# A change to a kernel

A Trainium2 kernel in raw Bass. Each change is traced through the code before it is run; then its result is given, and at the end why.

## The inputs

From the reference program:

~~~python
D_MODEL = 2048
BATCH = 1
SEQ = 512
DEPTH = 1
HEAD_DIM = 64
N_Q_HEADS = 16
N_KV_HEADS = 4
Q_PER_KV = N_Q_HEADS // N_KV_HEADS
ATTN_WIDTH = N_Q_HEADS * HEAD_DIM
KV_WIDTH = N_KV_HEADS * HEAD_DIM
WINDOW = 128
BLOCK = 128
ROPE_THETA = 500000.0
ROT_DIM = HEAD_DIM // 4
CONV_WIDTH = D_MODEL // 2
CONV_K = 3
N_MEM = 256
X_HEADS = 4
X_HEAD_DIM = 128
X_WIDTH = X_HEADS * X_HEAD_DIM
D_FF = -(-8 * D_MODEL // (3 * 256)) * 256
IN_SIZES = (ATTN_WIDTH, KV_WIDTH, KV_WIDTH, CONV_WIDTH, CONV_WIDTH, CONV_WIDTH, D_MODEL, D_MODEL)
IN_WIDTH = sum(IN_SIZES)
EPS = 1e-6
kernel_name = "hybrid_swa_sink_shortconv_gated_merge"
_drawn_inputs = setup_inputs
def setup_inputs(seed: int = 0) -> dict:
    key = jax.random.key(seed)
    ks = jax.random.split(key, 20)
    f32 = jnp.float32
    def nrm(k, shape, scale):
        return jax.random.normal(k, shape, f32) * scale
    L, D = DEPTH, D_MODEL
    return {
        "x": nrm(ks[0], (BATCH, SEQ, D), 1.0),
        "mem": nrm(ks[1], (BATCH, N_MEM, D), 1.0),
        "g_mix": 1.0 + nrm(ks[2], (L, D), 0.02),
        "w_in": nrm(ks[3], (L, D, IN_WIDTH), D ** -0.5),
        "conv_w": nrm(ks[4], (L, CONV_K, CONV_WIDTH), CONV_K ** -0.5),
        "sinks": nrm(ks[5], (L, N_Q_HEADS), 0.5),
        "w_attn_o": nrm(ks[6], (L, ATTN_WIDTH, D), ATTN_WIDTH ** -0.5),
        "w_conv_o": nrm(ks[7], (L, CONV_WIDTH, D), CONV_WIDTH ** -0.5),
        "w_out": nrm(ks[8], (L, D, D), D ** -0.5),
        "g_xattn": 1.0 + nrm(ks[9], (L, D), 0.02),
        "g_mem": 1.0 + nrm(ks[10], (L, D), 0.02),
        "w_xq": nrm(ks[11], (L, D, X_WIDTH), D ** -0.5),
        "w_xkv": nrm(ks[12], (L, D, 2 * X_WIDTH), D ** -0.5),
        "w_xo": nrm(ks[13], (L, X_WIDTH, D), X_WIDTH ** -0.5),
        "g_ffn": 1.0 + nrm(ks[14], (L, D), 0.02),
        "w_gate_up": nrm(ks[15], (L, D, 2 * D_FF), D ** -0.5),
        "w_down": nrm(ks[16], (L, D_FF, D), D_FF ** -0.5),
        "g_final": 1.0 + nrm(ks[17], (D,), 0.02),
    }
def setup_inputs(seed=0):
    import zlib
    import numpy as np
    out = dict(_drawn_inputs(seed))
    spreads = {}
    factors = {'g_mix': 2.914,
     'sinks': 64.0,
     'g_xattn': 8.0,
     'g_mem': 8.0,
     'g_ffn': 14.119,
     'g_final': 7.987}
    for name, (base, spread) in spreads.items():
        noise = np.random.default_rng([zlib.crc32(name.encode()), seed]).standard_normal(out[name].shape)
        drawn = base * np.exp(spread * noise) if base else spread * noise
        out[name] = __import__('jax').numpy.asarray(drawn.astype(out[name].dtype))
    for name, factor in factors.items():
        out[name] = (out[name] * factor).astype(out[name].dtype)
    return out
~~~

## The kernel

This version passes the check below. Parts that the changes do not touch are left out, as marked.

~~~python
from contextlib import ExitStack
from dataclasses import dataclass
import numpy as np
import concourse.bass as bass
from concourse import mybir
F32 = mybir.dt.float32
F32R = mybir.dt.float32r
ACT = mybir.ActivationFunctionType
ALU = mybir.AluOpType
P = 128
D = 2048
SEQ = 512
NMEM = 256
KT = D // P
TT = SEQ // P
MT = NMEM // P
HD = 64
# ... lines 18 to 24 left out
CT = CONV // P
TAPS = 3
XH = 4
XHD = 128
FF = -(-8 * D // (3 * 256)) * 256
HT = FF // P
CK = 4
SK = 16
DB = 8
EPS = 1e-6
NEG = -3.0e38
# ... lines 36 to 52 left out
B_DOWN = B_U0 + KT
# ... lines 54 to 63 left out
G_DOWN = G_U0 + 1
G_LAST = G_DOWN + 8
RAW = 4
SPL = 4
KP = KT // 2
TH = SEQ // 2
BLOCKS = HT - 4
# ... lines 71 to 73 left out
def x_units(k):
    first = [(3 * max(b - 1, 0) + 1) // 2 for b in (k, k + 1)]
# ... lines 76 to 87 left out
class Stage:
# ... lines 89 to 118 left out
    def number(self, name, b):
        return 14 * self.base + product_counts(self.blocks)[0][name, b]
    def halves(self):
        return 14 * (self.base + self.blocks)
# ... lines 123 to 128 left out
def build(nc, x, mem, g_mix, w_in, conv_w, sinks, w_attn_o, w_conv_o, w_out, g_xattn, g_mem,
          w_xq, w_xkv, w_xo, g_ffn, w_gate_up, w_down, g_final, rope, out):
    with ExitStack() as ctx:
        def sem(name):
            return ctx.enter_context(nc.semaphore(name))
        KB = 1024
        base = -(-nc.sbuf_base // 32) * 32
        size = 200 * KB + 7552
        ctx.enter_context(nc.sbuf_tensor("arena", [P, size + base - nc.sbuf_base], mybir.dt.uint8))
        def at(name, off, shape, dt=F32):
            return nc.alloc_sbuf_tensor_at(name, shape, dt, offset=base + off)
        h_both = at("h_both", 0, [P, 2, KT, SEQ], F32R)
        h_hi, h_lo = h_both[:, 0, :, :], h_both[:, 1, :, :]
        raw = at("raw", 64 * KB, [P, RAW, 2, 512])
        w_hi = at("w_hi", 80 * KB, [P, SPL, 512], F32R)
        w_lo = at("w_lo", 88 * KB, [P, SPL, 512], F32R)
# ... lines 145 to 177 left out
        m_f_ = [at(f"m{n}_f", o_ * KB, [P, KP, 2, TH])[:, :, 1, :] for n, o_ in ((1, 160), (2, 176))]
        u_pair = at("u_pair", 0, [P, KT, 2, 2, TH], F32R)
        s_res = at("s_res", 128 * KB, [P, 16, 2, SEQ], F32R)
        braw = [at(f"braw{i}", (64, 96)[i] * KB, [P, 4, KP, P]) for i in range(2)]
        gate_t = at("gate_t", 112 * KB, [P, 2, 2, SEQ])
        up_t = at("up_t", 120 * KB, [P, 2, 2, SEQ])
# ... lines 184 to 190 stand in the diff
        snap_c = at("snap_c", 194 * KB, [P, 2, TH])
        ybuf = at("ybuf", 196 * KB, [P, 2, SEQ])
        o = 200 * KB
        rbc = at("rbc", o, [P, SEQ]); o += 2 * KB
        pt_hi = at("pt_hi", o, [P, 2, 2, P], F32R); ssq = at("ssq", o, [P, SEQ]); o += 2 * KB
        mask = at("mask", o, [P, 256]); o += KB
        ident = at("ident", o, [P, P]); o += 512
# ... lines 198 to 203 left out
        rcol = at("rcol", o + 32, [P, TT])
        rtm = at("rtm", o + 64, [P, TT])
# ... lines 206 to 208 left out
        rtp = at("rtp", o + 192, [P, TT])
# ... lines 210 to 216 left out
        snap_a = ssq[:, :].rearrange("p (a n) -> p a n", a=2)
# ... lines 218 to 220 left out
        w_slots = [[w[:, i, :].rearrange("p (k n) -> p k n", k=4) for i in range(4)] for w in (w_hi, w_lo)]
# ... lines 222 to 226 left out
        def operand(st, name, kp):
            if name in ("P1", "P2", "P4"):
                kt, t2 = 2 * kp + (name != "P1"), int(name == "P4")
                if st is mix:
                    return u_pair[:, kt, t2, :, :].rearrange("p a n -> p (a n)"), u_pair[:, kt, t2, 0, :]
                return h_both[:, t2, kt, :], h_both[:, t2, kt, 0:TH]
            both = st.sums[{"Q5": 0, "P6": 1, "P7": 2, "P3": 3}[name]]
            return both[:, kp, :, :].rearrange("p a n -> p (a n)"), both[:, kp, 0, :]
        def weights(name, b):
            return braw[b % 2][:, {"P1": 0, "Q5": 0, "P6": 0, "P4": 0, "P7": 1, "P2": 2, "P3": 3}[name], :, :]
        def merged_place(k):
            return mrg_t[:, (k + KP) % KT, :, :]
        def act_place(i):
# ... lines 240 to 245 stand in the diff
        acc_dram = nc.dram_tensor("residual_spilled", [4, P, 4, SEQ], F32, kind="Internal").ap()
        x_dram = nc.dram_tensor("x_spilled", [P, KT, SEQ], F32, kind="Internal").ap()
        y_dram = nc.dram_tensor("branches_spilled", [KT, P, 2, SEQ], F32, kind="Internal").ap()
        mrg_dram = nc.dram_tensor("merged_spilled", [KT, P, SEQ], F32, kind="Internal").ap()
        bank = [ctx.enter_context(nc.psum_tensor(f"bank{i}", [P, 512], F32)) for i in range(8)]
        A, B = bank[0:4], bank[4:8]
        def banks(g):
            if g < G_OPROJ:
                return B if g >= G_CONV or g == 1 else A
            return B if (g - G_OPROJ) % 2 else A
        X_FIRST = {0: (4,), 1: (5,), 2: (6,), 3: (7,)}
        X_STEPS = {7: (8, 9), 8: (10, 11), 11: (12, 13), 12: (14, 15)}
        def x_bank(m):
            return bank[m] if m < 8 else B[m % 4]
        def x_before(m):
            return m - 3
        def regions(X, Y):
            return [[bk[:, :].rearrange("p (a n) -> p a n", a=2) for bk in pair]
                    for pair in ((X[0], X[3]), (X[1], Y[0]), (X[2], Y[1]))]
# ... lines 265 to 271 left out
        s_raw = [sem(f"raw_loaded{i}") for i in range(RAW)]
        s_hi = sem("weights_hi_ready")
        s_lo = sem("weights_lo_ready")
        s_used = sem("weights_used")
        s_done = sem("bank_done")
        s_freed = sem("bank_freed")
# ... lines 278 to 283 left out
        s_rcol = sem("x_rstd_ready")
# ... lines 285 to 310 left out
        s_sqr = sem("squares_ready")
# ... lines 312 to 336 left out
        s_ald = [sem(f"residual_reloaded{c}") for c in range(4)]
# ... lines 338 to 347 left out
        ffn = Stage(KT, BLOCKS, 0, ffn_snap, G_U0, B_DOWN, 0, *regions(B, A), s_both,
                    *ffn_slots, *block_sems)
        down = [Stage(KT + BLOCKS + DB * i, DB, 0, ffn_snap, G_DOWN + 4 * i + 3, B_DOWN + 4 * CK * (i + 1), 4 + 12 * i, *regions(B, A),
# ... lines 351 to 353 left out
        def quad_forms(i, n):
# ... lines 355 to 359 left out
            both = down[i].sums[m]
            return d_sum4 if n == 6 else d_sums[i][m], both[:, :, 0, :], both[:, :, 1, :]
        s_qld = s_x
# ... lines 363 to 365 left out
        s_add = [sem(f"residual_added{i}") for i in range(2)]
# ... lines 367 to 377 left out
        s_gy = sem("attention_then_conv_branch_gated")
        s_msp = [sem(f"merged_spilled{i}") for i in range(2)]
        s_mld = [sem(f"merged_loaded{n}") for n in range(7)]
        s_upp = sem("hidden_ready")
        s_ahi = sem("hidden_hi_ready")
# ... lines 383 to 390 stand in the diff
        s_v = sem("vector_step")
        block = ctx.enter_context(nc.Block())
        @block.sync
        def _(sp):
            sp.dma_start(x_nat[:, 0, :], x[0, 0:P, :]).then_inc(s_x[0], 16)
# ... lines 396 to 402 left out
            def load(n0, per, i, c, w, row, col):
                n = n0 + c
                free = 2 * (n - RAW) + 2
                if i is None:
                    if n >= RAW:
                        sp.wait_ge(s_lo, free)
                    src = w[row:row + 256, col:col + 512].rearrange("(b p) n -> p b n", p=P)
                    sp.dma_start(raw[:, n % RAW, :, :], src).then_inc(s_raw[n % RAW], 16)
                else:
                    need = sp.to_reg(i * (2 * per) + free)
                    src = w[bass.ds(row, 256), bass.ds(col, 512)].rearrange("(b p) n -> p b n", p=P)
                    sp.dma_start(raw[:, n % RAW, :, :], src).wait_op(s_lo, need, "sem-ge").then_inc(s_raw[n % RAW], 16)
# ... lines 415 to 433 left out
            def gate_load(b, q):
                if b == 0:
                    sp.wait_ge(s_lo, B_OPROJ + 7 * CT + 2 * q + 2)
                elif b == 1:
                    sp.wait_ge(s_mslo, 14)
                else:
                    sp.wait_ge(mix.lo, mix.number(("P7", "P4", "P3")[0 if q == 1 else 2 if q == 3 else 1], b - 2) + 2)
                col = (GA0, GC0)[q % 2] + b * P
                sp.dma_start(braw[b % 2][:, q, :, :], gates[q // 2][:, :, col:col + P]).then_inc(mix.raw[b % 2][q], 16)
# ... lines 443 to 447 left out
            def merged_load(n):
                k = range(4 * n, 4 * n + 4) if n < 3 else range(n + 9, n + 10)
                if n < 3:
                    sp.wait_ge(mix.used, mix.number(("Q5", "P6", "P7")[n], KT - 1) + 2)
                else:
                    sp.wait_ge(mix.used, mix.halves())
                for t in k[-2:]:
                    sp.wait_ge(s_msp[t % 2], 16 * (t // 2 + 1))
                first = (k[0] + KP) % KT
# ... lines 457 to 473 left out
            wgu, wd = w_gate_up[0], w_down[0]
# ... lines 475 to 478 left out
            halves = wgu.rearrange("(k e p) n -> e p k n", e=2, p=P)
            def block_load(b, q):
                if b == 0:
                    sp.wait_ge(s_lo, B_U0 + 8 + 2 * q + 2)
# ... lines 483 to 487 left out
                else:
                    sp.wait_ge(ffn.lo, ffn.number(("P7", "P4", "P3")[0 if q == 1 else 2 if q == 3 else 1], b - 2) + 2)
                col = (4 + b) * P + FF * (q % 2)
                sp.dma_start(braw[b % 2][:, q, :, :], halves[q // 2][:, :, col:col + P]).then_inc(ffn.raw[b % 2][q], 16)
# ... lines 492 to 496 left out
            def act_load(i):
                st = (ffn, *down)[i // CK]
                sp.wait_ge(ffn.used, st.number("Q5", st.blocks - 1) + 2)
# ... lines 500 to 503 left out
                sp.dma_start(act_place(i)[:, 1, :].bitcast(F32), hid_dram[act_tile(i)]).then_inc(s_hld[i % CK], 16)
            def quad_load(i, n):
                st = (ffn, *down)[i]
                h0, e, t2 = (CK + SK) * i + CK, n % 2, n // 2
                sp.wait_ge(ffn.used, st.number(("P1", "P2", "P6", "P4")[n], st.blocks - 1) + 2)
                for p in range(2):
                    sp.wait_ge(s_hsp[p], 16 * ((h0 + SK) // 2))
                dst = raw_21 if n == 2 else quad_forms(i, (0, 2, None, 5)[n])[0]
                src = hid_dram[h0:h0 + SK].rearrange("(k e) p (t n) -> e t p k n", e=2, t=2)[e, t2]
                sp.dma_start(dst, src).then_inc(s_qld[n], 16)
            def down_load(i, p):
                row, col = (CK + SK) * i * P + 256 * (p % 2), 512 * (p // 2)
                src = wd[row:row + 256, col:col + 512].rearrange("(b p) n -> p b n", p=P)
                n = (B_DOWN + 4 * CK * i) // 2 + p
                if p < RAW:
                    st = (ffn, *down)[i]
                    sp.wait_ge(ffn.lo, st.number("P7" if p == 1 else "P3" if p == 3 else "P4", st.blocks - 2) + 2)
                else:
                    sp.wait_ge(s_lo, 2 * (n - RAW) + 2)
                sp.dma_start(raw[:, n % RAW, :, :], src).then_inc(s_raw[n % RAW], 16)
            def down_block_load(i, b, q):
                st, before = down[i], (ffn, *down)[i]
                if b == 0:
                    sp.wait_ge(s_lo, B_DOWN + 4 * CK * i + 8 + 2 * q + 2)
                else:
                    last, n = (before, before.blocks - 1) if b == 1 else (st, b - 2)
                    sp.wait_ge(ffn.lo, last.number(("P7", "P4", "P3")[0 if q == 1 else 2 if q == 3 else 1], n) + 2)
# ... lines 531 to 554 stand in the diff
                for p in range(RAW, 8):
                    down_load(i, p)
                for q in range(4):
                    down_block_load(i, 0, q)
# ... lines 559 to 569 stand in the diff
            pool.memset(mask[:, :], 0.0).then_inc(s_const0, 1)
            pool.memset(ones[:, :], 1.0).then_inc(s_const, 1)
            pool.wait_ge(s_const0, 2)
            pool.affine_select(out=ident[:, :], in_=ident[:, :], compare_op=ALU.not_equal, fill=1.0,
                               base=0, pattern=[[-1, P]], channel_multiplier=1).then_inc(s_const, 1)
            pool.affine_select(out=mask[:, :], in_=mask[:, :], compare_op=ALU.is_gt, fill=NEG,
# ... lines 576 to 582 left out
            def branch_spill(n):
                kind, c = divmod(n, 4)
                pool.wait_ge(s_freed, 4 * (G_OPROJ + n) + 4)
                pool.dma_start(y_dram[4 * c:4 * c + 4].rearrange("j p a n -> p j a n")[:, :, kind, :],
                               tile4[:, :, :]).then_inc(s_ysp[n % 2], 16)
# ... lines 588 to 594 left out
            for i in range(2):
                pool.wait_ge(s_freed, 4 * (G_OPROJ + 7) + 2 * i + 2)
                pool.dma_start(y_dram[12 + 2 * i:14 + 2 * i].rearrange("j p a n -> p j a n")[:, :, 1, :],
                               tile4[:, 2 * i:2 * i + 2, :]).then_inc(s_ysp[i], 16)
# ... lines 599 to 607 left out
            pool.wait_ge(mix.used, mix.halves())
# ... lines 609 to 611 left out
            for c in range(4):
                pool.wait_ge(s_hs, 4 * c + 4)
                pool.dma_start(acc_dram[c], acc[:, 4 * c:4 * c + 4, :]).then_inc(s_asp[c], 16)
# ... lines 615 to 617 left out
            def group_added(u, c):
                pool.wait_ge(s_freed, 4 * (G_DOWN + (u // 12) * 4 + c) + 4)
                for g, t in enumerate((gate_t, up_t)):
                    pool.dma_start(acc_dram[c][:, 2 * g:2 * g + 2, :], t[:, u % 2, :, :], accum_op=ALU.add).then_inc(s_add[u % 2], 16)
            def block_added(st, b):
                pool.wait_ge(st.gf, st.base + b + 1)
                pool.dma_start(acc_dram[b // 2][:, 2 * (b % 2), :], gate_t[:, b % 2, 0, :], accum_op=ALU.add).then_inc(s_add[b % 2], 16)
                pool.wait_ge(st.uf, st.base + b + 1)
                pool.dma_start(acc_dram[b // 2][:, 2 * (b % 2) + 1, :], up_t[:, b % 2, 0, :], accum_op=ALU.add).then_inc(s_add[b % 2], 16)
# ... lines 627 to 633 left out
            pool.wait_ge(ffn.used, down[1].halves())
            pool.dma_start(gfin[:, :], g_final.partition_broadcast(P)).then_inc(s_gfin, 16)
        @block.tensor
        def _(pe):
            def wait_block(b0, per, i, k):
                pe.wait_ge(s_lo, b0 + k + 1 + (i * per if i is not None else 0))
            def columns(bk, k, n, hi, lo, width=SEQ, wait_bank=None, first=0):
                s = (first + k) % SPL
                for j in range(4):
# ... lines 643 to 648 left out
                    mm = pe.matmul(o_, w_lo[:, s, c], hi, start=False, stop=(k == n - 1))
# ... lines 650 to 653 left out
            def rows(bk, k, n, hi, lo, tiles, inc, wait_bank=None):
                s = k % SPL
                for j in tiles:
# ... lines 657 to 661 left out
                    mm = pe.matmul(bk[j][:, :], lo[:, c], w_hi[:, s, :], start=False, stop=(k == n - 1))
# ... lines 663 to 668 left out
            def square_sums(bk, n):
                pe.wait_ge(s_sqa, n)
                for t in range(TT):
                    mm = pe.matmul(bk[:, t:t + 1], ssq[:, t * P:(t + 1) * P], ones[:, 0:1], start=True, stop=True)
                mm.then_inc(s_sum, 1)
            def broadcast_rstd(bk, n):
                pe.wait_ge(s_rcol, n)
                for t in range(TT):
                    mm = pe.matmul(bk[:, t * P:(t + 1) * P], rcol[:, t:t + 1].to_broadcast([P, P]), ident[:, :],
# ... lines 678 to 680 left out
            def x_in(m):
                t, kg = divmod(m, 4)
# ... lines 683 to 686 left out
                for q in range(4):
                    k = 4 * kg + q
                    mm = pe.transpose(x_bank(m)[:, q * P:(q + 1) * P], x_nat[:, t, k * P:(k + 1) * P], ident[:, :])
# ... lines 690 to 697 left out
            def qkv_transposes(g, t):
                pe.wait_ge(s_stage, 4 * g + t + 1)
                src = stage[:, t, :, :].rearrange("p h d -> p (h d)") if g < 2 else kdup[:, t, :, :, :].rearrange("p h a d -> p (h a d)")
                for q in range(4):
                    mm = pe.transpose(banks(g)[t][:, q * P:(q + 1) * P], src[:, q * P:(q + 1) * P], ident[:, :])
# ... lines 703 to 727 left out
            def scores(u):
# ... lines 729 to 733 left out
                for e in range(2):
                    q, ks = slice(n * P, (n + 1) * P), slice((n - 1) * P + c0, (n + 1) * P)
                    pe.matmul((S0, S1)[e][:, c0:256], q_s[:, p, e, q], k_hi[:, p // 2, ks], start=True, stop=False)
                    mm = pe.matmul((S0, S1)[e][:, c0:256], q_s[:, p, e, q], k_lo[:, p // 2, ks], start=False, stop=True)
# ... lines 738 to 792 left out
            def product(st, name, b):
# ... lines 794 to 849 left out
                def wide():
                    for half in range(2):
# ... lines 852 to 854 left out
                        for q in range(4):
                            both, _ = operand(st, name, 4 * half + q)
                            mm = pe.matmul(r, st.slot_hi[st.slot(n + half)][:, q, :], both, start=(not on and half == 0 and q == 0),
# ... lines 858 to 860 left out
                def narrow():
                    for half in range(2):
                        pe.wait_ge(st.lo, n + half + 1)
                        for q in range(4):
                            _, u_h = operand(st, name, 4 * half + q)
                            mm = pe.matmul(r[:, 1, :], st.slot_lo[st.slot(n + half)][:, q, :], u_h, start=False,
# ... lines 867 to 876 left out
            def products(st):
                product(st, "P1", 0)
                product(st, "Q5", 0)
                for b in range(st.blocks):
                    for name, n in cycle_products(b, st.blocks):
                        product(st, name, n)
            def blocks_freed(st, c):
                end = st.base + st.blocks
                def f(j):
                    if c == 0:
                        pe.wait_ge((st.g2, st.u1, st.g1, st.g2)[j], end if j == 3 else end - 1)
                    elif j < 2:
                        pe.wait_ge((st.u1, st.g1)[j], end)
                    else:
                        pe.wait_ge(s_freed, 4 * st.last_group + j + 1)
                return f
            products(mix)
            for c in range(4):
                for k in range(KT):
# ... lines 896 to 898 left out
                    src = merged_place(k)
                    columns(banks(G_WOUT + c), k, KT, src[:, 0, :], src[:, 1, :], wait_bank=blocks_freed(mix, c) if c < 2 else freed(G_WOUT + c))
            for k in range(KT):
# ... lines 902 to 908 left out
                if 10 <= k < 14:
                    for m in range(2 * (k - 10), 2 * (k - 10) + 2):
                        kg, t = divmod(m, MT)
# ... lines 912 to 915 left out
                        for q in range(4):
                            mm = pe.transpose(B[1 + m % 3][:, q * P:(q + 1) * P],
                                              mem_n[:, t, (4 * kg + q) * P:(4 * kg + q + 1) * P], ident[:, :])
                        mm.then_inc(s_mT, 1)
# ... lines 920 to 936 left out
            def x_transposes(h):
                for c in range(MT):
# ... lines 939 to 942 left out
                    for t in range(TT):
                        pe.wait_ge(s_xp, TT * h + t + 1)
                        mm = pe.transpose(A[2 + c][:, t * P:(t + 1) * P], px[:, TT * h + t, c * P:(c + 1) * P], ident[:, :])
                    mm.then_inc(s_xpT, 1)
            for k in range(KT):
                wait_block(B_XV, 0, None, k)
                rows(banks(G_XV), k, KT, mem_t[:, k, 0, :], mem_t[:, k, 1, :], range(MT), 2, wait_bank=freed(G_XV))
# ... lines 950 to 954 left out
            for h in range(XH):
# ... lines 956 to 958 left out
                for c in range(MT):
                    mm = pe.matmul(B[h][:, :], vx[:, c, h * XHD:(h + 1) * XHD], pt_x[:, h, c, :],
                                   start=(c == 0), stop=(c == MT - 1))
                mm.then_inc(s_xoo, 1)
            for c in range(4):
                for k in range(XH):
# ... lines 965 to 971 left out
                    columns(banks(G_XO + c), k, XH, xo_t[:, k, 0, :], xo_t[:, k, 1, :], wait_bank=wb)
            def hidden(g, b, per_g, per_b, i, norm=False):
                for k in range(KT):
# ... lines 975 to 977 left out
                    columns(banks(g), k, KT, h_hi[:, k, :], h_lo[:, k, :], wait_bank=freed(g, per_g, i))
                    if norm and k == 12:
                        square_sums(A[0], 2 * KT)
                    if norm and k == 14:
                        broadcast_rstd(A[0], 3)
            hidden(G_G0, B_G0, 0, 0, None, norm=True)
# ... lines 984 to 990 stand in the diff
                    for k in range(CK):
                        wait_block(B_DOWN + CK * (4 * i + c), 0, None, k)
                        if c == 0:
# ... lines 994 to 1015 stand in the diff
                n = (b0 + k) // 2
                s = (b0 + k) % SPL
                if k % 2 == 0:
                    act.wait_ge(s_raw[n % RAW], 16 * (n // RAW + 1) + (i * (2 * per) if i is not None else 0))
                if k == SPL - 1 and g:
                    act.wait_ge(s_done, 4 * g + (i * (4 * gper) if i is not None else 0))
                elif b0 + k >= SPL:
                    before = g if k >= SPL else g - 1
                    act.wait_ge(s_used, b0 + k - SPL + 1 - before + (i * (per - gper) if i is not None else 0))
                sc = 1.0 if gain is None else gain[:, k:k + 1]
                nc.scalar.activation(w_hi[:, s, :], raw[:, n % RAW, (b0 + k) % 2, :], ACT.Copy, scale=sc).then_inc(s_hi, 1)
            def group(b0, g, n, gain=None, per=0, gper=0, i=None, after=None):
                for k in range(n):
                    hi(b0, g, k, gain, per, gper, i)
# ... lines 1030 to 1034 left out
            def x_hi(m):
                t, kg = divmod(m, 4)
                act.wait_ge(s_xT, m + 1)
                nc.scalar.activation(h_hi[:, 4 * kg:4 * kg + 4, t * P:(t + 1) * P],
                                     x_bank(m)[:, :].rearrange("p (k q) -> p k q", k=4), ACT.Copy).then_inc(s_xhi, 1)
            for m in range(4):
                x_hi(m)
                if m == 1:
                    act.wait_ge(s_parT, 1)
                    nc.scalar.activation(par[:, :], bank[7][:, 0:88], ACT.Copy).then_inc(s_par, 1)
                    act.wait_ge(s_par, 1)
            def root(n, dst, var):
                act.wait_ge(s_var, n)
                nc.scalar.activation(dst, var, ACT.Sqrt).then_inc(s_root, 1)
            def qk_hi(g, t):
                act.wait_ge(s_tr, 4 * g + t + 1)
                src, ts = banks(g)[t][:, :].rearrange("p (k q) -> p k q", k=4), slice(t * P, (t + 1) * P)
# ... lines 1052 to 1060 left out
            for g in range(4):
                for k in range(KT):
# ... lines 1063 to 1066 left out
                    if (g, k) in SQUARES:
# ... lines 1068 to 1070 left out
                        nc.scalar.activation(x_sq[:, :], x_nat[:, t, :], ACT.Square, accum_out=ssx[:, t:t + 1]).then_inc(s_ssx, 1)
# ... lines 1072 to 1075 left out
            def exps(u):
# ... lines 1077 to 1079 left out
                for e in range(2):
                    nc.scalar.activation(probs[:, r, e, c0:256], probs[:, r, e, c0:256], ACT.Exp, bias=s[:, 1, e:e + 1],
                                         accum_out=s[:, 2, e:e + 1])
# ... lines 1083 to 1100 left out
            for g in range(6):
                for k in range(KT):
# ... lines 1103 to 1108 left out
                    if g % 3 == 2 and k in (3, 6, 9, 12):
                        j, ct = k // 3 - 1, 4 * (g // 3) + k // 3 - 1
                        act.wait_ge(s_freed, 4 * (G_CONV + g - 1) + j + 1)
                        nc.scalar.activation(tile4[:, j, :], v_c[:, j, :], ACT.Copy,
                                             scale=par[:, 4 * KT + 2 * CT + ct:4 * KT + 2 * CT + ct + 1]).then_inc(s_tap, 1)
# ... lines 1114 to 1128 left out
                def f(j):
                    act.wait_ge(s_freed, 4 * g + j + 1 + (i * (4 * gper) if i is not None else 0))
                    nc.scalar.activation(tile4[:, j, :], tile4[:, j, :], func).then_inc(s_gate, 1)
# ... lines 1132 to 1290 left out
            def square(t, src, dst):
                if t % KT >= 4:
                    act.wait_ge(s_sqa, t - 3)
                nc.scalar.activation(dst, src, ACT.Square).then_inc(s_sqr, 1)
# ... lines 1295 to 1339 left out
            def x_exp(u):
                act.wait_ge(s_xm, u + 1)
                nc.scalar.activation(px[:, u, :], B[u % 4][:, 0:NMEM], ACT.Exp, bias=st_x[:, 1, u:u + 1],
                                     scale=XHD ** -0.5, accum_out=st_x[:, 2, u:u + 1]).then_inc(s_xe, 1)
# ... lines 1344 to 1394 left out
            def form_hi(i, n):
# ... lines 1396 to 1401 left out
                src, hi_, _ = quad_forms(i, n)
# ... lines 1403 to 1412 left out
            def classic_part(i, n):
                hi(B_DOWN + CK * (4 * i + n // CK), G_DOWN + 4 * i + n // CK, n % CK)
                if i < 2 and n in FORMS:
                    form_hi(i, FORMS[n])
                if i < 2 and n % CK == CK - 1 and n >= 2 * CK - 1:
                    for j in range(4):
                        group_out(i, n // CK - 1, j)
# ... lines 1420 to 1468 left out
            for k in range(SPL):
                if k == 2:
                    gate_second(ffn, BLOCKS - 1)
                act.wait_ge(ffn.used, ffn.halves() - SLOTS + k + 1)
# ... lines 1473 to 1477 left out
            for i, st in enumerate(down):
# ... lines 1479 to 1482 left out
                for b in range(DB - 1):
                    for name, n in cycle_products(b, DB):
# ... lines 1485 to 1489 left out
                        if name == "P6" and b == 0:
                            form_hi(i, 6)
                        if name == "P6" and b and n == b:
                            gate_second(st, b - 1)
                        if name == "P7":
# ... lines 1495 to 1498 left out
                block_hi(st, "P7", DB - 1)
                gate_second(st, DB - 2)
                block_hi(st, "P2", DB - 1)
                copy_p1_p6(st, DB - 1)
                block_hi(st, "P4", DB - 1)
                block_hi(st, "P3", DB - 1)
                copy_p1_p6_p7(st, DB - 1)
                for k in range(SPL):
                    if k == 2:
                        gate_second(st, DB - 1)
                    act.wait_ge(st.used, st.halves() - SLOTS + k + 1)
                    classic_part(i + 1, k)
                    hidden_hi(CK * (i + 1) + k)
# ... lines 1512 to 1532 stand in the diff
            def link(ins):
                ins.then_inc(s_v, 1)
                step[0] += 1
                dve.wait_ge(s_v, step[0])
            def rsqrt(n, dst, var, tmp, total):
                nc.vector.tensor_scalar(var, total, 1.0 / D, EPS, ALU.mult, ALU.add).then_inc(s_var, 1)
                dve.wait_ge(s_root, n)
                link(nc.vector.reciprocal(dst, dst))
                link(nc.vector.tensor_tensor(tmp, dst, dst, ALU.mult))
                link(nc.vector.tensor_tensor(tmp, tmp, var, ALU.mult))
                link(nc.vector.tensor_scalar(tmp, tmp, -0.5, 1.5, ALU.mult, ALU.add))
                return nc.vector.tensor_tensor(dst, dst, tmp, ALU.mult)
            def lo(b0, per, i, k, g=None):
                n = (b0 + k) // 2
                s = (b0 + k) % SPL
                dve.wait_ge(s_hi, b0 + k + 1 + (i * per if i is not None else 0))
                src = raw[:, n % RAW, (b0 + k) % 2, :]
                if g is None:
                    nc.vector.tensor_tensor(w_lo[:, s, :], src, w_hi[:, s, :], ALU.subtract).then_inc(s_lo, 1)
                else:
                    nc.vector.scalar_tensor_tensor(w_lo[:, s, :], src, g[:, k:k + 1], w_hi[:, s, :],
                                                   ALU.mult, ALU.subtract).then_inc(s_lo, 1)
            def group(b0, n, g=None, per=0, i=None, after=None):
                for k in range(n):
                    lo(b0, per, i, k, g)
# ... lines 1558 to 1562 left out
            def out_of(g, j, per=0, i=None):
                dve.wait_ge(s_freed, 4 * g + j + 1 + (i * per if i is not None else 0))
            def done(g, j, per=0, i=None):
                dve.wait_ge(s_done, 4 * g + j + 1 + (i * per if i is not None else 0))
            def x_lo(m):
                t, kg = divmod(m, 4)
                dve.wait_ge(s_xhi, m + 1)
                sl = (slice(None), slice(4 * kg, 4 * kg + 4), slice(t * P, (t + 1) * P))
                nc.vector.tensor_tensor(h_lo[sl], x_bank(m)[:, :].rearrange("p (k q) -> p k q", k=4), h_hi[sl],
                                        ALU.subtract).then_inc(s_xlo, 1)
# ... lines 1573 to 1585 left out
            def qkv_out(g, t):
                if g:
                    done(G_QKV + g + 1, t)
                else:
                    dve.wait_ge(s_done, 4 * G_QKV + 2 * t + 2)
# ... lines 1591 to 1593 left out
                nc.vector.tensor_scalar(stage[:, t, :, :].rearrange("p h d -> p (h d)"), ps[:, :], rcol[:, t:t + 1],
                                        None, ALU.mult).then_inc(s_freed, 1 if g else 2)
# ... lines 1596 to 1620 left out
            def qk_lo(g, t):
                dve.wait_ge(s_qhi, 4 * g + t + 1)
                src, ts = banks(g)[t][:, :].rearrange("p (k q) -> p k q", k=4), slice(t * P, (t + 1) * P)
                if g < 2:
                    for e in range(2):
                        r, other = slice(HD * e, HD * e + HD), slice(HD * (1 - e), HD * (1 - e) + HD)
                        last = nc.vector.tensor_tensor(q_s[other, 4 * g:4 * g + 4, e, ts], src[r],
                                                       q_s[r, 4 * g:4 * g + 4, e, ts], ALU.subtract)
                else:
                    nc.vector.tensor_tensor(k_lo[:, :, ts], src, k_hi[:, :, ts], ALU.subtract)
                    last = nc.vector.tensor_tensor(v_both[:, t, :, 1, :], stage[:, t, NKV:2 * NKV, :], v_both[:, t, :, 0, :],
# ... lines 1632 to 1640 left out
            def masked(u):
# ... lines 1642 to 1646 left out
                for e in range(2):
                    ins = nc.vector.tensor_tensor_reduce(out=probs[:, u % 3, e, c0:256], in0=A[e][:, c0:256], in1=mask[:, c0:256],
                                                         scale=HD ** -0.5, scalar=NEG, op0=ALU.add, op1=ALU.max,
                                                         accum_out=s[:, 0, e:e + 1])
# ... lines 1651 to 1666 left out
            def heads_sum(u):
# ... lines 1668 to 1670 left out
                for e in range(2):
                    q = slice(e * P, (e + 1) * P)
                    ins = nc.vector.tensor_tensor(o_sum[HD * e:HD * e + HD, u % 2, :], A[3][0:HD, q], o_low[0:HD, q], ALU.add)
# ... lines 1674 to 1737 left out
                def f(j):
                    done(g, j, per, i)
                    if g == G_G0:
                        dve.wait_ge(s_rbc, 3)
                    nc.vector.tensor_tensor(tile4[:, j, :], banks(g)[j][:, :], rbc[:, :], ALU.mult).then_inc(s_freed, 1)
# ... lines 1743 to 1957 left out
            def add_square(t, sq):
                dve.wait_ge(s_sqr, t + 1)
                if t % KT == 0:
                    nc.vector.tensor_copy(ssq[:, :], sq).then_inc(s_sqa, 1)
                else:
                    dve.wait_ge(s_sqa, t)
                    nc.vector.tensor_tensor(ssq[:, :], ssq[:, :], sq, ALU.add).then_inc(s_sqa, 1)
# ... lines 1965 to 1982 left out
            def rstd(n, bk):
                dve.wait_ge(s_sum, n)
                rsqrt(n + 2, rcol[:, :], rtm[:, :], rtp[:, :], bk[:, 0:TT]).then_inc(s_rcol, 1)
                dve.wait_ge(s_rcol, n + 1)
# ... lines 1987 to 2194 left out
            def form_lo(i, n):
                dve.wait_ge(s_dhi, 7 * i + {0: 1, 1: 2, 2: 3, 3: 4, 4: 5, 5: 6, 6: 7}[n])
                src, hi_, lo_ = quad_forms(i, n)
                nc.vector.tensor_tensor(lo_, src, hi_, ALU.subtract).then_inc(s_dlo, 1)
            FORMS = {8: 0, 9: 1, 10: 2, 11: 3, 13: 4, 14: 5}
            def classic_part(i, n):
                lo(B_DOWN + CK * (4 * i + n // CK), 0, None, n % CK)
                if i < 2 and n in (5, 6):
                    quad_sums(i, n - 5)
                if i < 2 and n in FORMS:
                    form_lo(i, FORMS[n])
# ... lines 2206 to 2216 left out
            for i, st in enumerate(down):
# ... lines 2218 to 2221 left out
                for b in range(DB - 1):
                    for name, n in cycle_products(b, DB):
# ... lines 2224 to 2242 left out
                        if name == "P7":
# ... lines 2244 to 2248 left out
                block_lo(st, "P7", DB - 1)
                block_lo(st, "P2", DB - 1)
                gate_joined(st, DB - 2)
                block_lo(st, "P4", DB - 1)
                up_first(st, DB - 2)
                block_lo(st, "P3", DB - 1)
                up_joined(st, DB - 2)
                up_second(st, DB - 1)
                gate_first(st, DB - 1)
                for k in range(SPL):
                    classic_part(i + 1, k)
                    hidden_lo(CK * (i + 1) + k)
                gate_joined(st, DB - 1)
                up_first(st, DB - 1)
                up_joined(st, DB - 1)
# ... lines 2264 to 2305 stand in the diff
    import concourse.bacc as bacc
    from concourse.bass_utils import run_bass_kernel_spmd
    nc = bacc.Bacc("TRN2", target_bir_lowering=False, num_devices=1)
    arrays, args = {}, []
    for name in _INS:
# ... lines 2311 to 2315 left out
    args.append(nc.dram_tensor("out_0_dram", (1, SEQ, D), F32, kind="ExternalOutput").ap())
# ... lines 2317 to 2319 left out
~~~

## The check

Each version is built for the chip and then run in the instruction-level simulator with its race detector on. The run must end, and the outputs must be finite and agree with the reference within bounds. A version can fail by a data race, a semaphore race, a deadlock, NaN or inf, wrong values, a read of memory that it has not written, or a refusal by the build. The simulator fills memory that was never written with NaN and refuses most reads of bytes that still belong to an earlier tile.

## Change 1, to the kernel above

~~~diff
--- before.py
+++ after.py
@@ -184,7 +184,10 @@
         acc_end = at("acc_end", 144 * KB, [P, KT, SEQ])
         raw_21 = at("raw_21", 144 * KB, [P, KP, 2, TH])[:, :, 0, :]
         gfin = at("gfin", 176 * KB, [P, D])
-        y_out = at("y_out", 0, [P, TT, D])
+        y_out = at("y_out", 96 * KB, [P, TT, D])
+        end_raw = at("end_raw", 0, [P, RAW, 2, 512])
+        end_hi = at("end_hi", 16 * KB, [P, 3 * CK, 512], F32R)
+        end_lo = at("end_lo", 40 * KB, [P, 3 * CK, 512], F32R)
         tile4 = at("tile4", 192 * KB, [P, 4, SEQ])
         pt_x = at("pt_x", 96 * KB, [P, XH, MT, SEQ])
         snap_b = at("snap_b", 192 * KB, [P, 2, TH])
@@ -240,6 +243,20 @@
             return s_res[:, (0, 12, 0)[i // CK] + i % CK, :, :]
         def act_tile(i):
             return (CK + SK) * (i // CK) + i % CK
+        END = [(t, c) for c in range(4) for t in range(3)] + [(3, c) for c in range(4)]
+        def end_weight(c, k):
+            if c == 0:
+                return w_hi[:, k % SPL, :], w_lo[:, k % SPL, :]
+            return end_hi[:, CK * (c - 1) + k, :], end_lo[:, CK * (c - 1) + k, :]
+        def end_source(n):
+            p = n // 2
+            return raw[:, p, n % 2, :] if p < RAW else end_raw[:, p - RAW, n % 2, :]
+        def end_bank(i):
+            first, second = banks(G_LAST), banks(G_LAST + 1)
+            return (first[0], first[1], first[2], second[2], first[3], second[0], second[3], second[1])[i % 8]
+        def y_part(i):
+            t, c = END[i]
+            return y_out[:, t, 512 * c:512 * c + 512]
         def evicted(n, j):
             return (gate_t, up_t)[j // 2][:, n % 2, j % 2, :]
         hid_dram = nc.dram_tensor("hidden_spilled", [HT, P, SEQ], F32, kind="Internal").ap()
@@ -383,8 +400,8 @@
         s_alo = sem("hidden_lo_ready")
         s_hsp = [sem(f"hidden_spilled{i}") for i in range(2)]
         s_hld = [sem(f"hidden_loaded{i}") for i in range(CK)]
-        s_fT = sem("final_transposed")
-        s_y = sem("y_ready")
+        s_y = sem("y_ready_by_vector")
+        s_ys = sem("y_ready_by_scalar")
         s_out = sem("out_stored")
         s_var = sem("variance_ready")
         s_root = sem("root_ready")
@@ -531,24 +548,28 @@
                 row, col = ((CK + SK) * i + CK) * P, 2 * P * b + P * (q % 2)
                 src = wd[row:row + SK * P].rearrange("(k e p) n -> e p k n", e=2, p=P)
                 sp.dma_start(braw[b % 2][:, q, :, :], src[q // 2][:, :, col:col + P]).then_inc(ffn.raw[b % 2][q], 16)
+            def residual_load(c):
+                for p in range(2):
+                    sp.wait_ge(s_add[p], 32 * (9 + c))
+                sp.wait_ge(ffn.used, down[1].number("P6" if c < 2 else "P7", DB - 1) + 2)
+                sp.dma_start(acc_end[:, 4 * c:4 * c + 4, :], acc_dram[c]).then_inc(s_ald[c], 16)
+            def end_load(p):
+                row, col = (CK + SK) * 2 * P + 256 * (p % 2), 512 * (p // 2)
+                src = wd[row:row + 256, col:col + 512].rearrange("(b p) n -> p b n", p=P)
+                sp.wait_ge(ffn.used, down[1].number("P2", DB - 1) + 2)
+                sp.dma_start(end_raw[:, p - RAW, :, :], src).then_inc(s_qld[p - RAW], 16)
             for i in range(3):
                 for p in range(RAW):
                     down_load(i, p)
                 for k in range(CK):
                     act_load(CK * i + k)
                 if i == 2:
-                    for c in range(2):
-                        for p in range(2):
-                            sp.wait_ge(s_add[p], 32 * (9 + c))
-                        sp.wait_ge(ffn.used, down[1].number("P6", DB - 1) + 2)
-                        sp.dma_start(acc_end[:, 4 * c:4 * c + 4, :], acc_dram[c]).then_inc(s_ald[c], 16)
+                    residual_load(0)
+                    residual_load(1)
                     for p in range(RAW, 8):
-                        down_load(i, p)
-                    for c in range(2, 4):
-                        for p in range(2):
-                            sp.wait_ge(s_add[p], 32 * (9 + c))
-                        sp.wait_ge(ffn.used, down[1].number("P7", DB - 1) + 2)
-                        sp.dma_start(acc_end[:, 4 * c:4 * c + 4, :], acc_dram[c]).then_inc(s_ald[c], 16)
+                        end_load(p)
+                    residual_load(2)
+                    residual_load(3)
                     continue
                 for n in (0, 2, 1, 3):
                     quad_load(i, n)
@@ -559,11 +580,18 @@
                 for b in range(1, DB):
                     for q in (1, 0, 2, 3):
                         down_block_load(i, b, q)
-            for m in range(2 * TT):
-                t, f = m // 2, slice((m % 2) * (D // 2), (m % 2 + 1) * (D // 2))
-                sp.wait_ge(s_y, 2 * (m + 1))
-                sp.dma_start(out[0, t * P:(t + 1) * P, f], y_out[:, t, f]).then_inc(s_out, 16)
-            sp.wait_ge(s_out, 16 * 2 * TT)
+            for t in range(TT - 1):
+                sp.wait_ge(s_ys, 2 * t + 2)
+                sp.wait_ge(s_y, 2 * t + 2)
+                sp.dma_start(out[0, t * P:(t + 1) * P, :], y_out[:, t, :]).then_inc(s_out, 16)
+            for c in (2, 0, 3, 1):
+                f = slice(512 * c, 512 * c + 512)
+                if c < 2:
+                    sp.wait_ge(s_ys, 7 + c)
+                else:
+                    sp.wait_ge(s_y, 5 + c)
+                sp.dma_start(out[0, 3 * P:4 * P, f], y_out[:, 3, f]).then_inc(s_out, 16)
+            sp.wait_ge(s_out, 16 * 7)
         @block.gpsimd
         def _(pool):
             pool.memset(ident[:, :], 0.0).then_inc(s_const0, 1)
@@ -984,7 +1012,7 @@
             pe.wait_ge(s_rbc, 3)
             hidden(G_U0, B_U0, 0, 0, None)
             products(ffn)
-            for i in range(3):
+            for i in range(2):
                 for c in range(4):
                     g = G_DOWN + 4 * i + c
                     free = blocks_freed((ffn, *down)[i], c) if c < 2 else freed(g)
@@ -994,22 +1022,34 @@
                             pe.wait_ge(s_alo, CK * i + k + 1)
                         act = act_place(CK * i + k)
                         columns(banks(g), k, CK, act[:, 0, :], act[:, 1, :], wait_bank=free)
-                if i < 2:
-                    products(down[i])
-            FB = banks(G_LAST)
-            square_sums(FB[0], 3 * KT)
-            for m in range(TT * 4):
-                t, kg = divmod(m, 4)
-                bk = bank[(m + 1) % 8] if FB is A else bank[(m + 5) % 8]
-                if m >= 7:
-                    pe.wait_ge(s_y, m - 7 if m > 7 else 1)
-                if m == 7:
-                    pe.wait_ge(s_rcol, 4)
-                if m >= 8:
-                    pe.wait_ge(s_y, m - 7)
+                products(down[i])
+            first, second = blocks_freed(down[1], 0), blocks_freed(down[1], 1)
+            def end_rows(i):
+                t, c = END[i]
+                if i < 8:
+                    (first, first, first, second, first, second, second, second)[i]((0, 1, 2, 2, 3, 0, 3, 1)[i])
+                else:
+                    pe.wait_ge(s_freed, 4 * G_LAST + i - 7)
+                if t == 0:
+                    pe.wait_ge(s_ald[c], 16)
                 for q in range(4):
-                    mm = pe.transpose(bk[:, q * P:(q + 1) * P], acc_end[:, 4 * kg + q, t * P:(t + 1) * P], ident[:, :])
-                mm.then_inc(s_fT, 1)
+                    pe.matmul(end_bank(i)[:, q * P:(q + 1) * P], acc_end[:, 4 * c + q, t * P:(t + 1) * P], ident[:, :],
+                              start=(q == 0), stop=False, is_transpose=True)
+            def end_products(i):
+                t, c = END[i]
+                ts = slice(t * P, (t + 1) * P)
+                for k in range(CK):
+                    wait_block(B_DOWN + CK * (8 + c), 0, None, k)
+                    if i == 0:
+                        pe.wait_ge(s_alo, 2 * CK + k + 1)
+                    act, (hi, lo) = act_place(2 * CK + k), end_weight(c, k)
+                    pe.matmul(end_bank(i)[:, :], act[:, 0, ts], hi, start=False, stop=False)
+                    pe.matmul(end_bank(i)[:, :], act[:, 0, ts], lo, start=False, stop=False)
+                    mm = pe.matmul(end_bank(i)[:, :], act[:, 1, ts], hi, start=False, stop=(k == CK - 1))
+                mm.then_inc(s_done, 1)
+            for i in range(16):
+                end_rows(i)
+                end_products(i)
         @block.scalar
         def _(act):
             def hi(b0, g, k, gain=None, per=0, gper=0, i=None):
@@ -1512,21 +1552,41 @@
                 if i == 0:
                     for n in range(SPL, 4 * CK):
                         classic_part(1, n)
-            def f_sq(c):
-                def f(j):
-                    act.wait_ge(s_freed, 4 * (G_LAST + c) + j + 1)
-                    square(2 * KT + 4 * c + j, acc_end[:, 4 * c + j, :], tile4[:, j, :])
-                return f
             for n in range(SPL, 4 * CK):
-                classic_part(2, n)
-                if n >= 2 * CK:
-                    f_sq(n // CK - 2)(n % CK)
-            for j in range(4):
-                f_sq(2)(j)
+                m = B_DOWN + 2 * 4 * CK + n
+                if n == SPL:
+                    act.wait_ge(ffn.used, down[1].halves())
+                if n % 2 == 0 and n < 2 * RAW:
+                    act.wait_ge(s_raw[m // 2 % RAW], 16 * (m // 2 // RAW + 1))
+                elif n % 2 == 0:
+                    act.wait_ge(s_qld[n // 2 - RAW], 16 * 4)
+                nc.scalar.activation(end_hi[:, n - SPL, :], end_source(n), ACT.Copy).then_inc(s_hi, 1)
             nc.scalar.activation(rtm2[:, :], rmem[:, :], ACT.Sqrt)
-            for j in range(4):
-                f_sq(3)(j)
-            root(5, rcol[:, :], rtm[:, :])
+            def rows_square(i):
+                t, c = END[i]
+                act.wait_ge(s_done, 4 * G_LAST + i + 1)
+                if i >= 2:
+                    act.wait_ge(s_sqr, 2 * KT + i - 1)
+                nc.scalar.activation(tile4[:, i % 2, :], end_bank(i)[:, :], ACT.Square,
+                                     accum_out=ssq[:, 4 * t + c:4 * t + c + 1]).then_inc(s_sqr, 1)
+            def rows_scale(t):
+                for c in range(2):
+                    y = y_out[:, t, 512 * c:512 * c + 512]
+                    nc.scalar.activation(y, y, ACT.Copy, scale=rcol[:, t:t + 1]).then_inc(s_ys, 1)
+            for i in range(12):
+                rows_square(i)
+            root(5, rcol[:, 0:3], rtm[:, 0:3])
+            act.wait_ge(s_rcol, 4)
+            rows_scale(0)
+            rows_square(12)
+            rows_scale(1)
+            rows_square(13)
+            rows_scale(2)
+            rows_square(14)
+            rows_square(15)
+            root(6, rcol[:, 3:4], rtm[:, 3:4])
+            act.wait_ge(s_rcol, 5)
+            rows_scale(3)
         @block.vector
         def _(dve):
             step = [0]
@@ -2264,42 +2324,43 @@
                 if i == 0:
                     for n in range(SPL, 4 * CK):
                         classic_part(1, n)
-            def last_sum(t):
-                g, j = G_LAST + t // 4, t % 4
-                done(g, j)
-                if j == 0:
-                    dve.wait_ge(s_ald[t // 4], 16)
-                nc.vector.tensor_tensor(acc_end[:, t, :], acc_end[:, t, :], banks(g)[j][:, :], ALU.add).then_inc(s_freed, 1)
-            def last_square(t):
-                add_square(2 * KT + t, tile4[:, t % 4, :])
             for n in range(SPL, 4 * CK):
-                classic_part(2, n)
-                if n >= 2 * CK:
-                    last_sum(n - 2 * CK)
-                if n >= 2 * CK + 2:
-                    last_square(n - 2 * CK - 2)
-            for t in range(8, 12):
-                last_sum(t)
-                last_square(t - 2)
-            last_square(10)
-            last_square(11)
-            last_sum(12)
-            last_sum(13)
-            for t in range(14, KT):
-                last_sum(t)
-                last_square(t - 2)
-            last_square(KT - 2)
-            last_square(KT - 1)
-            FB = banks(G_LAST)
-            rstd(3, FB[0])
+                dve.wait_ge(s_hi, B_DOWN + 2 * 4 * CK + n + 1)
+                nc.vector.tensor_tensor(end_lo[:, n - SPL, :], end_source(n), end_hi[:, n - SPL, :], ALU.subtract).then_inc(s_lo, 1)
+            def rows_gain(i):
+                dve.wait_ge(s_sqr, 2 * KT + i + 1)
+                c = END[i][1]
+                nc.vector.tensor_tensor(y_part(i), end_bank(i)[:, :], gfin[:, 512 * c:512 * c + 512], ALU.mult).then_inc(s_freed, 1)
+            def rows_rstd(n, t0, nt):
+                tiles = slice(t0, t0 + nt)
+                squares = ssq[:, 4 * t0:4 * (t0 + nt)].rearrange("p (t c) -> p t c", c=4)
+                link(nc.vector.tensor_reduce(rtp[:, tiles], squares, mybir.AxisListType.X, ALU.add))
+                rsqrt(n, rcol[:, tiles], rtm[:, tiles], rtp[:, tiles], rtp[:, tiles]).then_inc(s_rcol, 1)
+            def rows_scale(t):
+                dve.wait_ge(s_rcol, 4)
+                for c in range(2, 4):
+                    y = y_out[:, t, 512 * c:512 * c + 512]
+                    dve.wait_ge(s_freed, 4 * G_LAST + END.index((t, c)) + 1)
+                    nc.vector.tensor_scalar(y, y, rcol[:, t:t + 1], None, ALU.mult).then_inc(s_y, 1)
             dve.wait_ge(s_gfin, 16)
-            for m in range(TT * 4):
-                t, kg = divmod(m, 4)
-                bk = bank[(m + 1) % 8] if FB is A else bank[(m + 5) % 8]
-                dve.wait_ge(s_fT, m + 1)
-                f = slice(512 * kg, 512 * kg + 512)
-                nc.vector.scalar_tensor_tensor(y_out[:, t, f], bk[:, :], rcol[:, t:t + 1], gfin[:, f],
-                                               ALU.mult, ALU.mult).then_inc(s_y, 1)
+            for i in range(12):
+                if i == 2:
+                    for p in range(2):
+                        dve.wait_ge(s_add[p], 32 * 12)
+                rows_gain(i)
+            rows_rstd(5, 0, 3)
+            rows_scale(0)
+            rows_gain(12)
+            rows_scale(1)
+            rows_gain(13)
+            rows_scale(2)
+            rows_gain(14)
+            dve.wait_ge(s_sqr, 2 * KT + 16)
+            rows_rstd(6, 3, 1)
+            dve.wait_ge(s_rcol, 5)
+            nc.vector.tensor_scalar(y_part(14), y_part(14), rcol[:, 3:4], None, ALU.mult).then_inc(s_y, 1)
+            nc.vector.scalar_tensor_tensor(y_part(15), end_bank(15)[:, :], rcol[:, 3:4], gfin[:, 3 * 512:4 * 512],
+                                           ALU.mult, ALU.mult).then_inc(s_y, 1)
 _INS = ["x", "mem", "g_mix", "w_in", "conv_w", "sinks", "w_attn_o", "w_conv_o", "w_out", "g_xattn", "g_mem",
         "w_xq", "w_xkv", "w_xo", "g_ffn", "w_gate_up", "w_down", "g_final"]
 def kernel(**inputs):
~~~

### Trace

1. Hunks in order.
- Buffers: `y_out` moves from 0 to 96 KB. New `end_raw` is at 0, `end_hi` at 16 KB and `end_lo` at 40 KB.
- Helpers: `END`, `end_weight`, `end_source`, `end_bank`, `y_part`.
- Semaphores: `s_fT` goes and `s_ys` arrives.
- SP: the last four weight pairs go to `end_raw` on `s_qld` (= `s_x`), and seven output stores replace eight.
- PE: the last down group becomes token-major, with fp32 transposes of `acc_end` and F32R products in one bank.
- ACT: `end_hi`, squares into `tile4[:, i % 2, :]`, accumulators into `ssq`, and part of the scaling.
- DVE: `end_lo`, gain, two reciprocal roots, the rest of the scaling.

2. Layout. `end_raw` is 4*2*512*4 = 16 KB (0..16). `end_hi` is 12*2 KB = 24 KB (16..40), and `end_lo` covers 40..64. These lie on `h_both` (64 KB), which P1, P2 and P4 of `down[1]` read. `y_out` is 32 KB, 96..128: tiles 0 and 1 on `braw[1]` (96..112), tile 2 on `gate_t` (112..120), tile 3 on `up_t` (120..128). `acc_end` (144..176), `gfin` (176..184) and `act_place(8..11)` (128..144) are disjoint from it.

3. Is `end_raw` loaded too early? It covers `h_both[:, 0, 0:8]`, read by P1 and P2. `end_load` waits `ffn.used >= number("P2", 7) + 2`. The weights' order P7, P2, P4, P3 for block 7 puts P4 and P3 last, and P4 reads half 1 (32 KB up). P1 is issued ahead of its block, so it precedes P2. `cycle_products` is left out, but nothing printed contradicts this.

4. `end_hi` and `end_lo` reach P4's half. ACT has `if n == SPL: act.wait_ge(ffn.used, down[1].halves())`, and DVE waits for `s_hi` of B_DOWN+32+n+1, which follows it. That closes the overwrite.

5. Weight indices. n=4 gives `raw[:, 2, 0]`; n=8 gives `end_raw[:, 0, 0]`; n=15 gives `end_raw[:, 3, 1]`. `end_weight(1, 0)` is slot 0 = n-4, and `end_weight(3, 3)` is 11. PE waits `s_lo >= B_DOWN + 4*(8+c) + k + 1`, the number of the matching `end_lo`. `s_qld` reaches 64 as one x load, two quad loads and one end load; the x loads of tiles 1 to 3 are partly left out.

6. PSUM. Transpose q=0 has start=True and clears the bank's bits; q=1..3 find clear bits and overwrite. By the Trainium skill's PSUM page, an fp32 transpose sets the bits on its outputs, unlike a narrow one, so the F32R products with start=False add to the residual. The output is 512 fp32, one bank. Shapes are [128,128] stationary and [128,512] moving. Fine.

7. Bank reuse. i=0,1,2 take first[0..2] with `first(0..2)`; i=3 takes second[2] with `second(2)`; i=4..7 take first[3], second[0], second[3], second[1], with matching arguments. i=8 waits `s_freed` 4*G_LAST+1, given by `rows_gain(0)`, itself behind ACT's square. i=15 waits +8. Sound.

8. Counts at the tail. `s_sqr` starts at 32; `rows_gain(i)` waits 33+i. `rows_rstd(5)` raises `s_rcol` to 4 and `rows_rstd(6)` to 5, matching the roots 5 and 6. `s_ys` runs 2, 4, 6, 7, 8. `s_y` runs 2, 4, 6, then 7 for (3,2) and 8 for (3,3). SP waits 7+c for c=0,1 and 5+c for c=2,3. Seven stores give 112. No cycle appears: ACT does squares 0..11, DVE gains 0..11, root, scale, square 12.

9. `y_out` against the accumulating DMAs. Tile 2 is first written at i=2, and DVE waits there for both `s_add` at 384. Units 0..23 make 12 per parity at 32 each, so 384 is the total. Tiles 0 and 1 lie on `braw[1]`, whose DVE reads precede the `s_lo` increments that PE waits for ahead of `s_done`, and whose ACT reads precede square 0, which DVE waits for on `s_sqr`. Closed.

10. ACT's scratch. `rows_square(0)` writes `tile4[:, 0, :]`, bytes 192..194 KB, and `ssq[:, 0:1]`; `rows_square(1)` writes 194..196 KB. Those bytes are exactly `snap_b` (192), `snap_c` (194) and `snap_a` (an alias of `ssq`). The stages carry `ffn_snap`, and ACT fills snapshots with `copy_p1_p6(st, DB - 1)` and `copy_p1_p6_p7(st, DB - 1)`. Is every DVE reader of block 7's snapshots finished before square 0?

11. DVE's order: `gate_first(st, 7)`, then for k in 0..3 `classic_part(2, k)` and `hidden_lo(8 + k)`, and only then `gate_joined(st, 7)`, `up_first(st, 7)`, `up_joined(st, 7)`. Square 0 waits only for `s_done >= 4*G_LAST + 1`. PE reaches that after:
- `first(0)`, that is g2 at end-1, about block 6;
- `s_ald[0]`, which needs `s_add` at 288, blocks 0 and 1;
- `s_alo` up to 12 and `s_lo` up to B_DOWN+36, both raised by DVE before `gate_joined(st, 7)`.
None comes from the three joins. i=1 adds `first(1)`, u1 at end-1, again block 6. The first PE wait that covers `up_first(7)` is at i=3, where c=1 and `s_lo` must reach B_DOWN+37, raised by an `end_lo` that DVE issues after the joins; `second(0)` (u1 at end) follows at i=5.

12. Does ACT itself wait for DVE in between? Its `end_hi` loop waits `ffn.used`, `s_raw` and `s_qld` only; squares 0 and 1 have no `s_sqr` wait. The removed `f_sq` had `act.wait_ge(s_freed, 4 * (G_LAST + c) + j + 1)`, raised by `last_sum`, which DVE ran after `up_joined(7)`. That edge ordered `tile4` and `ssq` behind the joins, and it is gone. Separate engines have only semaphores between them, so a join's read and the ACT write have no order on the printed lines.

13. The bodies of `gate_joined` and `up_joined` and the definition of `ffn_snap` are left out. The finding rests on the joins reading one of the three snapshots: `gate_second` on ACT releases the bank, so the DVE join has to fetch the P1+P6 part from its copy.

14. Weighing. Banks, counts, weight slots, the output region and the stores close. The open place is ACT's first two squares on 192..196 KB and `ssq` against DVE's last joins of `down[1]`, whose guard left with `f_sq`. If the joins read the snapshots, the race detector should meet that first, as a data race. If the snapshots lie elsewhere, the version would pass.

Verdict before the run: it fails with a data race (chance of passing: 38 in 100).

### Result

The version passed the check. It also gave the right result on a Trainium2 chip.

## Why change 1 passed

A near version failed with a data race:

~~~text
PsumBankConflict: PSUM bank conflict (core 0): DVE READ(bank4) and the earlier Activation READ(bank4) both use PSUM bank 4, partitions 0-31, and nothing orders them: the earlier instruction is Activation instruction #2354 and engine DVE is only synchronized with Activation instructions through #2352.
Prior Instruction I-24675 : ACT Activation wait:S[bank_done]>=157 out=[dt.float32@tile4_110_set:[[2048, 128], [1, 512]], dt.float32@ssq_117_set:[[512, 128], [1, 1]]] in=[dt.float32@bank4_set:[[512, 128], [1, 512]], 0, 1, 0] func=ActivationFunctionType.Square  update:S[squares_ready]++1
[cut]
~~~

From that version to this one:

~~~diff
--- before.py
+++ after.py
@@ -1031,5 +1031,4 @@
                 else:
                     pe.wait_ge(s_freed, 4 * G_LAST + i - 7)
-                    pe.wait_ge(s_sqr, 2 * KT + i - 7)
                 if t == 0:
                     pe.wait_ge(s_ald[c], 16)
@@ -2330,9 +2329,8 @@
                 nc.vector.tensor_tensor(end_lo[:, n - SPL, :], end_source(n), end_hi[:, n - SPL, :], ALU.subtract).then_inc(s_lo, 1)
             def rows_gain(i):
-                done(G_LAST + i // 4, i % 4)
+                dve.wait_ge(s_sqr, 2 * KT + i + 1)
                 c = END[i][1]
                 nc.vector.tensor_tensor(y_part(i), end_bank(i)[:, :], gfin[:, 512 * c:512 * c + 512], ALU.mult).then_inc(s_freed, 1)
             def rows_rstd(n, t0, nt):
-                dve.wait_ge(s_sqr, 2 * KT + 4 * (t0 + nt))
                 tiles = slice(t0, t0 + nt)
                 squares = ssq[:, 4 * t0:4 * (t0 + nt)].rearrange("p (t c) -> p t c", c=4)
@@ -2340,5 +2338,5 @@
                 rsqrt(n, rcol[:, tiles], rtm[:, tiles], rtp[:, tiles], rtp[:, tiles]).then_inc(s_rcol, 1)
             def rows_scale(t):
-                dve.wait_ge(s_rcol, 4 + t // 3)
+                dve.wait_ge(s_rcol, 4)
                 for c in range(2, 4):
                     y = y_out[:, t, 512 * c:512 * c + 512]
@@ -2358,7 +2356,10 @@
             rows_scale(2)
             rows_gain(14)
-            rows_gain(15)
+            dve.wait_ge(s_sqr, 2 * KT + 16)
             rows_rstd(6, 3, 1)
-            rows_scale(3)
+            dve.wait_ge(s_rcol, 5)
+            nc.vector.tensor_scalar(y_part(14), y_part(14), rcol[:, 3:4], None, ALU.mult).then_inc(s_y, 1)
+            nc.vector.scalar_tensor_tensor(y_part(15), end_bank(15)[:, :], rcol[:, 3:4], gfin[:, 3 * 512:4 * 512],
+                                           ALU.mult, ALU.mult).then_inc(s_y, 1)
 _INS = ["x", "mem", "g_mix", "w_in", "conv_w", "sinks", "w_attn_o", "w_conv_o", "w_out", "g_xattn", "g_mem",
         "w_xq", "w_xkv", "w_xo", "g_ffn", "w_gate_up", "w_down", "g_final"]
~~~

The easiest place to break is the double read of each result bank. ACT's `rows_square(i)` and DVE's `rows_gain(i)` both read `end_bank(i)`. The Trainium skill's PSUM page counts ScalarE-read with VectorE-read on one bank and quadrant as a collision; the message states the same rule.

In the near version, `done(G_LAST + i // 4, i % 4)` waits for `s_done` at 4*G_LAST+i+1, exactly the value that ACT's square waits for, so both readers were released together. The message names the pair: the ACT Square into `tile4` with its accumulator in `ssq`, waiting `bank_done>=157`, and a DVE read of bank4. As 157 = 4*39+1, i=0 fits.

Here `dve.wait_ge(s_sqr, 2 * KT + i + 1)` waits for 33+i. Each square adds one from 32, so square i has completed. For i=15, `dve.wait_ge(s_sqr, 2 * KT + 16)` precedes the fused read of `end_bank(15)`. PE then needs only `s_freed`: DVE's release of bank i already follows ACT's read, so the dropped PE wait on `s_sqr` was implied.

The trace in hindsight. The argument of steps 10 to 14 reached a wrong verdict. The addresses in step 10 recount for `tile4` against `snap_b` and `snap_c`, but each square writes only one column of `ssq`, not all of `snap_a`. The order in step 11 agrees with the printed lines. The weak link is step 13, which infers that the joins of block 7 read the snapshots. No printed line says which buffers `ffn_snap` holds or that those joins read `snap_a`, `snap_b` or `snap_c`. The definitions alone show overlapping addresses, not a live reader, so a possible overlap was ranked as the likely outcome. The detector reported no such pair. Whether another wait orders the joins or other bytes are read is not pinned by the printed code.

Step 12 is right that the `s_freed` wait in `f_sq` went away. It leaves out who wrote `ssq`: before the change DVE itself did, in `add_square`, after the joins and behind its own wait on `s_sqr`. Losing one edge did not establish a race.

The real risk got half a sentence in step 7, "itself behind ACT's square", and a bare count in step 8. Comparing `act.wait_ge(s_done, 4 * G_LAST + i + 1)` with `dve.wait_ge(s_sqr, 2 * KT + i + 1)` would have shown two readers of one bank, deliberately put in sequence. The bank, weight-slot and store counts in steps 5 to 9 recount correctly.

To carry over. When a change lets ScalarE and VectorE both read a matmul's bank, check that the second reader waits for the first reader's completion, not merely for the matmul. Treat overlapping addresses as a race only once a printed line shows a live reader or writer that nothing orders.
